# A change to a kernel

A Trainium2 kernel in Tile. Each change is traced through the code before it is run; then its result is given, and at the end why.

## The inputs

From the reference program:

~~~python
D_MODEL = 1024
BATCH = 1
SEQ = 512
DEPTH = 2
GRID_W = 64
CTX_LEN = 256
EPS = 1e-6
FOURIER_HEADS = 4
FOURIER_HEAD_DIM = D_MODEL // 8
FOURIER_WIDTH = FOURIER_HEADS * FOURIER_HEAD_DIM
HEAD_DIM = 64
N_Q_HEADS = (D_MODEL // 2) // HEAD_DIM
N_KV_HEADS = 2
GQA_GROUP = N_Q_HEADS // N_KV_HEADS
ATTN_WIDTH = N_Q_HEADS * HEAD_DIM
KV_WIDTH = N_KV_HEADS * HEAD_DIM
Q_END = FOURIER_WIDTH + ATTN_WIDTH
IN_WIDTH = Q_END + 2 * KV_WIDTH
MIX_WIDTH = FOURIER_WIDTH + ATTN_WIDTH
WINDOW = 128
BLOCK = 128
ROPE_THETA = 10000.0
POOL_WINDOWS = (2, 4, 8, 16)
POOL_GROUP = D_MODEL // len(POOL_WINDOWS)
FFN_HIDDEN = ((-(-8 * D_MODEL // 3)) + 255) // 256 * 256
N_EVEN = (DEPTH + 1) // 2
N_ODD = DEPTH // 2
kernel_name = "hybrid_fourier_window_pool_dit"
_drawn_inputs = setup_inputs
def setup_inputs(seed: int = 0) -> dict:
    key = jax.random.key(seed)
    ks = jax.random.split(key, 18)
    f32 = jnp.float32
    def nrm(k, shape, s=1.0):
        return s * jax.random.normal(k, shape, f32)
    return {
        'x': nrm(ks[0], (BATCH, SEQ, D_MODEL)),
        'c': nrm(ks[1], (BATCH, D_MODEL)),
        'ctx': nrm(ks[2], (BATCH, CTX_LEN, D_MODEL)),
        'c_ctx': nrm(ks[3], (D_MODEL,)),
        'ada_w': nrm(ks[4], (DEPTH, D_MODEL, 6 * D_MODEL), 0.5 * D_MODEL ** -0.5),
        'ada_b': nrm(ks[5], (DEPTH, 6 * D_MODEL), 0.02),
        'norm_mix_g': 1.0 + nrm(ks[6], (DEPTH, D_MODEL), 0.05),
        'norm_ffn_g': 1.0 + nrm(ks[7], (DEPTH, D_MODEL), 0.05),
        'mix_in_w': nrm(ks[8], (N_EVEN, D_MODEL, IN_WIDTH), D_MODEL ** -0.5),
        'mix_out_w': nrm(ks[9], (N_EVEN, MIX_WIDTH, D_MODEL), MIX_WIDTH ** -0.5),
        'attn_sink': nrm(ks[10], (N_EVEN, N_Q_HEADS), 0.5),
        'pool_w': nrm(ks[11], (N_ODD, len(POOL_WINDOWS), POOL_GROUP, POOL_GROUP), POOL_GROUP ** -0.5),
        'pool_scale': 1.0 + nrm(ks[12], (N_ODD, D_MODEL), 0.1),
        'ffn_w1': nrm(ks[13], (DEPTH, D_MODEL, FFN_HIDDEN), D_MODEL ** -0.5),
        'ffn_w3': nrm(ks[14], (DEPTH, D_MODEL, FFN_HIDDEN), D_MODEL ** -0.5),
        'ffn_w2': nrm(ks[15], (DEPTH, FFN_HIDDEN, D_MODEL), FFN_HIDDEN ** -0.5),
        'final_g': 1.0 + nrm(ks[16], (D_MODEL,), 0.05),
    }
def setup_inputs(seed=0):
    import zlib
    import numpy as np
    out = dict(_drawn_inputs(seed))
    spreads = {}
    factors = {'ctx': 3.798, 'norm_mix_g': 3.625, 'norm_ffn_g': 2.669, 'attn_sink': 8.0}
    for name, (base, spread) in spreads.items():
        noise = np.random.default_rng([zlib.crc32(name.encode()), seed]).standard_normal(out[name].shape)
        drawn = base * np.exp(spread * noise) if base else spread * noise
        out[name] = __import__('jax').numpy.asarray(drawn.astype(out[name].dtype))
    for name, factor in factors.items():
        out[name] = (out[name] * factor).astype(out[name].dtype)
    return out
~~~

## The kernel

This version passes the check below. Parts that the changes do not touch are left out, as marked.

~~~python
from contextlib import ExitStack
import concourse.bass as bass
import concourse.tile as tile
from concourse import mybir
from concourse.masks import make_identity
from concourse._compat import with_exitstack
F32 = mybir.dt.float32
F32R = mybir.dt.float32r
BF16 = mybir.dt.bfloat16
AF = mybir.ActivationFunctionType
ALU = mybir.AluOpType
AX = mybir.AxisListType
PSUM = bass.MemoryType.PSUM
P = 128
T = 512
L = 256
KT = 8
D = 1024
NHID = 22
GROUPS = [(0, 8), (8, 8), (16, 6)]
QUARTERED = (frozenset(range(6, NHID)), frozenset(range(4, NHID)))
NA = 16
EPS = 1e-6
WINS = (2, 4, 8, 16)
NEG = -1e38
# ... lines 26 to 50 left out
):
    nc = tc.nc
    cp = ctx.enter_context(tc.tile_pool(name="cp", bufs=1))
    wp_ = ctx.enter_context(tc.tile_pool(name="wp", bufs=3))
    pb = ctx.enter_context(tc.tile_pool(name="pb", bufs=2))
    mm = ctx.enter_context(tc.tile_pool(name="mm", bufs=3, space=PSUM))
    fl = ctx.enter_context(tc.tile_pool(name="fl", bufs=1, space=PSUM))
    wide = ExitStack()
    ss = wide.enter_context(tc.tile_pool(name="ss", bufs=2, space=PSUM))
    def act(out, in_, func=AF.Copy, **kw):
        return nc.scalar.activation(out=out, in_=in_, func=func, **kw)
    DVE, ACT, PE = mybir.EngineType.DVE, mybir.EngineType.Activation, mybir.EngineType.PE
    def last(engine):
        return next(q for q in reversed(nc.cur_bb.bb.instructions) if q.engine == engine)
    def pinned(engine, f, *a):
        with tc.issue_after(last(engine)):
            f(*a)
    def f32(ap):
        return ap.bitcast(F32)
    def big(name):
        return pb.tile([P, 4, T], F32R, tag="b8", bufs=4, name=name)
    def pick(pool, tag):
        return pb if tag == "tmp" else pool
    cond_sb = cp.tile([P, KT, 2], F32, name="cond_sb")
    nc.sync.dma_start(out=cond_sb, in_=cond)
    h = cp.tile([P, KT, T], F32, name="h")
    for i, j in ((0, 2), (2, 4), (4, 6), (6, 8)):
        nc.sync.dma_start(out=h[:, i:j, :], in_=xT[:, i:j, :])
    adaB_sb = cp.tile([P, 2, 48], F32, name="adaB_sb")
    g_sb = cp.tile([P, 6, KT], F32, name="g_sb")
    sink_sb = cp.tile([P, 8], F32, name="sink_sb")
    ones = cp.tile([P, P], F32, name="ones")
    nc.vector.memset(ones, 1.0)
    eps = cp.tile([P, 1], F32, name="eps")
    nc.vector.memset(eps, EPS)
    ident = cp.tile([P, P], F32, name="ident")
    make_identity(nc, ident)
    identb = cp.tile([P, P], BF16, name="identb")
    nc.vector.tensor_copy(identb, ident)
    mask_f = wp_.tile([P, 2, P], F32, tag="whi", bufs=3, name="mask_f")
    nc.vector.memset(mask_f, 0.0)
    nc.gpsimd.affine_select(out=mask_f[:, 0, :], in_=mask_f[:, 0, :], pattern=[[1, P]],
                            compare_op=ALU.is_ge, fill=NEG, base=0, channel_multiplier=-1)
    nc.gpsimd.affine_select(out=mask_f[:, 1, :], in_=mask_f[:, 1, :], pattern=[[-1, P]],
                            compare_op=ALU.is_ge, fill=NEG, base=0, channel_multiplier=1)
    mask = cp.tile([P, 2, P], BF16, name="mask")
    nc.vector.tensor_copy(mask, mask_f)
    nsink = cp.tile([P, 8], F32, name="nsink")
    condB = cp.tile([P, D], F32, name="condB")
    def raw_tile(n, name):
        return wp_.tile([P, n], F32, tag="raw", bufs=4, name=name)
    alt = {"pool": None}
    class Stream:
        def __init__(self, units, LD=4, LS=2):
            self.units, self.LD, self.LS, self.raw, self.ready, self.used = units, LD, LS, [], [], 0
            self.whole, self.slots = {i for i, u in enumerate(units) if len(u) > 2}, 0
        def load(self, n):
            while len(self.raw) < min(n, len(self.units)):
                src, m = self.units[len(self.raw)][:2]
                self.raw.append(raw_tile(m, "w_r"))
                nc.sync.dma_start(out=self.raw[-1], in_=src)
        def fill(self, used):
            while len(self.ready) < min(used + self.LS, len(self.units)):
                k = len(self.ready)
                if k in self.whole:
                    break
                self.load(k + 1)
                self.ready.append(self.split(self.raw[k]))
            self.load(used + self.LD)
        def split(self, src):
            n = src.shape[-1]
            hi, lo = self.slots_for(n)
            act(hi, src)
            nc.vector.tensor_tensor(lo, src, f32(hi), op=ALU.subtract)
            return hi, lo
        def slots_for(self, n):
            pool, t = (wp_, "") if alt["pool"] is None or self.slots % 2 == 0 else (alt["pool"], "2")
            self.slots += 1
            return [pool.tile([P, n], F32R, tag=w + t, bufs=3, name=m) for w, m in (("whi", "w_h"), ("wlo", "w_l"))]
        def take(self, n):
            k = len(self.ready)
            self.load(k + n)
            self.ready += [None] * n
            return self.raw[k:k + n]
        def skip(self, n):
            self.used += n
            self.load(self.used + self.LD)
        def get(self):
            self.used += 1
            self.fill(self.used)
            return self.ready[self.used - 1]
        def peek(self, n):
            self.load(self.used + n + 1)
            return self.raw[self.used + n]
    def passes(acc, w, m, start, stop, shared=False):
        (wh, wl), (mh, ml) = w, m
        nc.tensor.matmul(acc, wh, mh, start=start, stop=False, skip_group_check=shared)
        nc.tensor.matmul(acc, wl, mh, start=False, stop=False, skip_group_check=shared)
        nc.tensor.matmul(acc, wh, ml, start=False, stop=stop, skip_group_check=shared)
    def ada_load(src, alloc):
        units = []
        for u in range(4):
            units.append(alloc())
            nc.sync.dma_start(out=units[-1], in_=src[:, 2 * u:2 * u + 2, :].rearrange("p k c -> p (k c)"))
        return units
    def ada_cols(rows, ps2, nt, ncond):
        for t in range(nt):
            nc.tensor.transpose(ps2[:, t * P:(t + 1) * P], rows[:, t * P:(t + 1) * P], ident)
        red = cp.tile([P, nt, ncond], F32, tag=f"adared{nt}", bufs=2, name="red")
        v = ps2.rearrange("p (t g c) -> p t c g", t=nt, g=4, c=32)[:, :, 0:ncond, :]
        nc.vector.tensor_reduce(out=red, in_=v, op=ALU.add, axis=AX.X)
        return red
    ada = [cp.tile([P, 48], F32, name=f"ada{l}") for l in range(2)]
    class AdaCols:
        def __init__(self, blocks):
            self.tasks = [(l, t) for l, t0 in blocks for t in range(t0, t0 + 8)]
            self.raw, self.done, self.alone = [], 0, False
        def load(self, n):
            while len(self.raw) < min(n, len(self.tasks)):
                l, t = self.tasks[len(self.raw)]
                self.raw.append(pf.tile([P, 1024], F32, tag="adar", bufs=1, name="ada_r") if self.alone
                                else raw_tile(1024, "ada_r"))
                nc.sync.dma_start(out=self.raw[-1], in_=adaR[48 * l + t])
        def step(self, ahead=1):
            if self.done == len(self.tasks):
                return
            self.load(self.done + 1)
            (l, t), r = self.tasks[self.done], self.raw[self.done]
            nc.vector.scalar_tensor_tensor(out=r, in0=r, scalar=1.0, in1=condB, op0=ALU.mult, op1=ALU.mult,
                                           accum_out=ada[l][:, t:t + 1])
            self.done += 1
            if t % 8 == 7:
                c = slice(t - 7, t + 1)
                nc.vector.tensor_tensor(ada[l][:, c], ada[l][:, c], adaB_sb[:, l, c], op=ALU.add)
            self.load(self.done + ahead)
    class Norm:
        def __init__(self, pool, n, warm_at=1, sq=("tmp", 8, "tmp", 8), eng=None, direct=1, pool_at=()):
            self.pool_at = pool_at
            self.pool, self.n, self.warm_at, self.sq, self.eng = pool, n, warm_at, sq, eng
            self.nacc, self.parts = KT - direct, []
        def add(self, kt, src):
            sq, n = self.sq, self.n
            tag, bufs = sq[:2] if kt else sq[2:]
            s = pick(self.pool, tag).tile([P, n], F32, tag=tag, bufs=bufs, name="sq")
            if kt in self.pool_at:
                nc.gpsimd.tensor_tensor(s, src, src, op=ALU.mult)
            else:
                act(s, src, AF.Square)
            if kt == self.warm_at:
                warm = cp.tile([P, 1], F32, tag="warm", bufs=2, name="warm")
                act(warm, s[:, 0:1], AF.Sqrt)
            if kt == 0 or kt >= self.nacc:
                self.parts.append(s)
            else:
                (self.eng or nc.vector).tensor_tensor(self.parts[0], self.parts[0], s, op=ALU.add)
        def rstd_cols(self, ps=None):
            if ps is None:
                ps = mm.tile([P, 512], F32, tag="mm", name="nrm_ps")
            nb = self.n // P
            for m, src_ in enumerate(self.parts):
                for b in range(nb):
                    nc.tensor.matmul(ps[:, b:b + 1], src_[:, b * P:(b + 1) * P], ones[:, 0:1],
                                     start=(m == 0 and b == 0), stop=(m == len(self.parts) - 1 and b == nb - 1))
            std = cp.tile([P, nb], F32, tag="stdc", bufs=2, name="std")
            act(std, ps[:, 0:nb], AF.Sqrt, scale=1.0 / D, bias=eps)
            rs = cp.tile([P, nb], F32, tag="stdc", bufs=2, name="rs")
            nc.vector.reciprocal(out=rs, in_=std)
            return rs
        def rstd_short(self):
            rs = self.rstd_cols()
            bc = mm.tile([P, 512], F32, tag="mm", name="bc_ps")
            for b in range(self.n // P):
                nc.tensor.matmul(bc[:, b * P:(b + 1) * P], rs[:, b:b + 1].broadcast_to([P, P]), ident, start=True,
                                 stop=True)
            return bc
        def rstd(self, evac=False, banks=None):
            n, nb = self.n, self.n // P
            R = 32 * nb
            ps = banks[0] if banks else mm.tile([P, 512], F32, tag="mm", name="nrm_ps")
# ... lines 230 to 234 left out
            std = cp.tile([P, P], F32, tag="std", bufs=2, name="std")
            act(std[:R], ps[:R, 0:P], AF.Sqrt, scale=1.0 / D, bias=eps[:R])
            rs = cp.tile([P, P], F32, tag="std", bufs=2, name="rs")
            nc.vector.reciprocal(out=rs[:R], in_=std[:R])
            bc = banks[1] if banks else mm.tile([P, 512], F32, tag="mm", name="bc_ps")
# ... lines 240 to 244 left out
            rstd = self.pool.tile([P, n], F32, tag="Uh" if n == T else "gr", bufs=1, name="rstd")
            act(rstd, bc[:, :n])
            return rstd
    class Lead:
        def __init__(self, l, A, alloc, wb):
            self.l, self.A, self.alloc, self.hs = l, A, alloc, []
            self.wb = [wb[:, 0:P], wb[:, P:2 * P]]
        def shift(self, m, raw):
            for k in range(KT):
                b, r = ada[self.l][:, 24 + k:25 + k], raw[:, k * P:(k + 1) * P]
                if k == 0:
                    nc.vector.tensor_scalar_mul(self.wb[m], r, b)
                else:
                    nc.vector.scalar_tensor_tensor(out=self.wb[m], in0=r, scalar=b, in1=self.wb[m], op0=ALU.mult,
                                                   op1=ALU.add)
        def add(self, kt):
            hi, lo = self.alloc(kt, 0), self.alloc(kt, 1)
            scaled(h[:, kt, :], self.A[:, kt:kt + 1], hi, lo)
            self.hs.append((hi, lo))
        def product(self):
# ... lines 265 to 267 left out
            self.hp = ss.tile([P, 1024], F32, tag="s", name="h_ps")
# ... lines 269 to 273 left out
            ps = mm.tile([P, 512], F32, tag="mm", name="sh_ps")
            for m in range(2):
                nc.tensor.matmul(ps[:, m:m + 1], self.wb[m], ones[:, 0:1], start=True, stop=True)
            b = cp.tile([P, 2], F32, tag="lb", bufs=1, name="lb")
            act(b, ps[:, 0:2])
            self.b = b
        def result(self, rstd, sf):
            rb = sf("rb")
            act(rb, rstd)
            z1 = sf("z1")
            nc.vector.tensor_tensor(z1, self.hp[:, 0:512], rb, op=ALU.mult)
            si = sf("si")
            act(si, z1, AF.Silu, bias=self.b[:, 0:1])
            z3 = sf("z3")
            nc.vector.tensor_tensor(z3, self.hp[:, 512:1024], rb, op=ALU.mult)
            av = sf("av")
            nc.vector.scalar_tensor_tensor(out=av, in0=z3, scalar=self.b[:, 1:2], in1=si, op0=ALU.add, op1=ALU.mult)
            return av
    def scaled(h_, a, hi, lo):
        act(hi, h_, scale=a)
        nc.vector.scalar_tensor_tensor(out=lo, in0=h_, scalar=a, in1=f32(hi), op0=ALU.mult, op1=ALU.subtract)
    def norm_apply(pool, src, n, rstd, A, B, hi, lo, late=None, u=None):
        if u is None:
            u = pb.tile([P, n], F32, tag="tmp", bufs=8, name="nrm_u")
        nc.vector.scalar_tensor_tensor(out=u, in0=src, scalar=A, in1=rstd, op0=ALU.mult, op1=ALU.mult)
        act(hi, u, AF.Identity, bias=B)
        if late:
            late()
        def low():
            nc.vector.scalar_tensor_tensor(out=lo, in0=u, scalar=B, in1=f32(hi), op0=ALU.add, op1=ALU.subtract)
        if late is None:
            low()
        return low
    def scale_cols(l, t0, gi, name):
        a = cp.tile([P, KT], F32, name=name)
        nc.vector.scalar_tensor_tensor(out=a, in0=ada[l][:, t0:t0 + KT], scalar=1.0, in1=g_sb[:, gi, :],
                                       op0=ALU.add, op1=ALU.mult)
        return a
    def ffn_units(l):
        u = []
        for gi, (j0, nj) in enumerate(GROUPS):
            for j in range(j0, j0 + nj):
                whole = (True,) if j in QUARTERED[l] else ()
                u += [(w1[l, j], 1024) + whole, (w3[l, j], 1024) + whole]
            u += [(w2a[l, gi, dt] if gi < 2 else w2b[l, dt], nj * P) for dt in range(KT)]
        return u
    def wo_unit(dt, half):
        return wo[dt][:, half * 512:half * 512 + 512], 512
    ws = Stream([(wf[i], 1024) for i in range(4)] + [wo_unit(dt, half) for half in range(2) for dt in range(KT)]
                + ffn_units(0) + [(wp[0], 1024), (wp[1], 1024)] + ffn_units(1))
    with ExitStack() as es:
        pa = es.enter_context(tc.tile_pool(name="pa", bufs=1))
        pt = es.enter_context(tc.tile_pool(name="pt", bufs=2))
        def sl(name, n=512, dt=F32, tag="tmp", bufs=8):
            return pick(pt, tag).tile([P, n], dt, tag=tag, bufs=bufs, name=name)
        condS = sl("condS", n=256, tag="gr", bufs=1).rearrange("p (k c) -> p k c", k=KT)
        nc.vector.memset(condS, 0.0)
        act(condS[:, :, 0:2], cond_sb, AF.Silu)
        warm = cp.tile([P, 1], F32, tag="warm", bufs=2, name="warm")
        act(warm, condS[:, 0, 0:1], AF.Sqrt, scale=0.0)
        nx = Norm(pt, T, warm_at=None, direct=3, pool_at=(1, 4))
        for k in range(KT):
            nx.add(k, h[:, k, :])
        xn = []
        s1 = ss.tile([P, 1024], F32, tag="s", name="s_kv")
        s2 = ss.tile([P, 1024], F32, tag="s", name="s_cx")
        rstd_x = nx.rstd(evac=True)
        ctx_sb = [sl("ctx_sb", tag="ft", bufs=4) for _ in range(4)]
        ctx_v = [ctx_sb[k // 2][:, (k % 2) * L:(k % 2 + 1) * L] for k in range(KT)]
        XH, XL = [[big(n) for _ in range(2)] for n in ("XH", "XL")]
        perm_sb = pa.tile([P, P], F32, name="perm_sb")
        St = sl("St", tag="Ul", bufs=1)
        misc = s2[:, 512:1024]
        mcols, nu = [], [0]
        def unit():
            nu[0] += 1
            return raw_tile(512, "ada_q") if nu[0] % 3 == 0 else sl("ada_q", tag="q", bufs=8)
        adau = []
        def ada_rows(units, ps, n):
            for u, r in enumerate(units):
                for k in range(2):
                    kt = 2 * u + k
                    g = kt % 4
                    nc.tensor.matmul(ps[32 * g:32 * g + 32, :], condS[:, kt, :], r[:, k * n:(k + 1) * n],
                                     start=(kt < 4), stop=(kt >= 4), tile_position=(0, 32 * g))
        def mod_rows(kt):
            ada_rows(adau[kt], misc[:, 0:256], 256)
            rows = sl("rows", n=256)
            act(rows, misc[:, 0:256])
            return rows
        def mod_cols(kt, rows):
            red = ada_cols(rows, misc[:, 256:512], 2, 2)
            m = cp.tile([P, 2, 2], F32, name=f"mcol{kt}")
            b = adaB_sb[:, 0, kt:kt + 9:8]
            nc.vector.tensor_tensor(m, red, b.unsqueeze(2).broadcast_to([P, 2, 2]), op=ALU.add)
            a = cp.tile([P, 2], F32, name=f"acol{kt}")
            nc.vector.tensor_scalar(a, m[:, 1, :], 1.0, g_sb[:, 0, kt:kt + 1], op0=ALU.add, op1=ALU.mult)
            mcols.append((a, m))
        wkv = []
        war = []
        def load_kt(kt):
            raw = sl("wa_r", n=774, tag="d3", bufs=8)[:, 0:768]
            adau.append(ada_load(adaP[kt], unit))
            if kt == 0:
                nc.sync.dma_start(out=adaB_sb, in_=adaB)
                nc.sync.dma_start(out=g_sb, in_=gains)
            nc.sync.dma_start(out=raw, in_=wa[kt])
            war.append(raw)
        wsp = []
        def split_w(kt):
            raw = war[kt]
            wh = wp_.tile([P, 512], F32R, tag="whi", bufs=3, name="wa_h")
            act(wh, raw[:, 0:512])
            wl = wp_.tile([P, 512], F32R, tag="wlo", bufs=3, name="wa_l")
            nc.vector.tensor_tensor(wl, raw[:, 0:512], f32(wh), op=ALU.subtract)
            if kt % 2 == 0:
                wkv.append([sl("wkv", n=640, dt=F32R, tag="p", bufs=10) for _ in range(2)])
            kh, kl = [t[:, (kt % 2) * 256:(kt % 2) * 256 + 256] for t in wkv[-1]]
            act(kh, raw[:, 512:768])
            nc.vector.tensor_tensor(kl, raw[:, 512:768], f32(kh), op=ALU.subtract)
            wsp.append((wh, wl, kh, kl))
        def prep_x(kt):
            a, m = mcols[kt]
            xh, xl = XH[kt // 4][:, kt % 4, :], XL[kt // 4][:, kt % 4, :]
            norm_apply(pt, h[:, kt, :], T, rstd_x, a[:, 0:1], m[:, 0, 0:1], xh, xl)
            xn.append((xh, xl))
        def project_x(kt, tiles):
            wh, wl, kh, kl = wsp[kt]
            for j in tiles:
                if j < 2:
                    w = (kh[:, j * P:(j + 1) * P], kl[:, j * P:(j + 1) * P])
                else:
                    w = (wh[:, (j - 2) * P:(j - 1) * P], wl[:, (j - 2) * P:(j - 1) * P])
                passes(accs[j], w, xn[kt], kt == 0, kt == KT - 1)
        cn = []
        def prep_ctx(kt):
            a, m = mcols[kt]
            c = sl("cn", dt=F32R, tag="gf"[kt % 2], bufs=(2, 4)[kt % 2])
            ch, cl = c[:, 0:L], c[:, L:2 * L]
            norm_apply(pt, ctx_v[kt], L, rstd_c, a[:, 1:2], m[:, 0, 1:2], ch, cl)
            cn.append((ch, cl))
        def project_ctx(kt):
            for j in range(2):
                c0 = (kt % 2) * 256 + j * P
                w = [t[:, c0:c0 + P] for t in wkv[kt // 2]]
                passes(s2[:, j * L:(j + 1) * L], w, cn[kt], kt == 0 and j == 0, kt == KT - 1 and j == 1)
        dh, dl = [], []
        def dft_constants():
            for c0, n in ((0, 772), (772, 774)):
                dr = raw_tile(n, "dft_r")
                nc.sync.dma_start(out=dr, in_=dft[:, c0:c0 + n])
                a = sl("dh", n=774, dt=F32R, tag="d3", bufs=8)
                act(a[:, :n], dr)
                b = sl("dl", n=774, dt=F32R, tag="d3", bufs=8)
                nc.vector.tensor_tensor(b[:, :n], dr, f32(a[:, :n]), op=ALU.subtract)
                dh.append(a)
                dl.append(b)
# ... lines 431 to 443 left out
        accs += [mm.tile([P, 512], F32, tag="mm", name=f"q_ps{j}") for j in range(3)]
        accs.append(fl.tile([P, 512], F32, tag="fl", name="q_ps3"))
# ... lines 446 to 479 left out
        KH = [sl(f"KH{i}", n=774, dt=F32R, tag="d3", bufs=8) for i in range(2)]
        KL = [sl(f"KL{i}", n=774, dt=F32R, tag="d3", bufs=8) for i in range(2)]
        QS = [sl(f"QS{i}", dt=F32R, tag="q", bufs=8) for i in range(8)]
        VS = pa.tile([P, 6, 2, 64], F32, name="VS")
        def take(src, sw):
            r0 = sl("r_0", n=640, tag="p", bufs=10)[:, 0:512]
            act(r0, src)
            return r0, sw
        def swap(r0, sw):
            nc.tensor.matmul(sw, perm_sb, r0, start=True, stop=True)
            t1 = sl("r_t1")
            nc.gpsimd.tensor_tensor(t1, r0, Ct, op=ALU.mult)
            return t1, sw
        def rot(t1, sw):
            t2 = sl("r_t2")
            nc.vector.tensor_tensor(t2, sw, St, op=ALU.mult)
            r = sl("r_r")
            nc.vector.tensor_tensor(r, t1, t2, op=ALU.add)
            return r
        def split_k(src, c0, n):
            for kv in range(2):
                a, b = slice(64 * kv, 64 * kv + 64), slice(64 - 64 * kv, 128 - 64 * kv)
                act(KH[kv][a, c0:c0 + n], src[a, :])
                nc.vector.tensor_tensor(KL[kv][a, c0:c0 + n], src[a, :], f32(KH[kv][a, c0:c0 + n]), op=ALU.subtract)
                act(KH[kv][b, c0:c0 + n], src[a, :])
                act(KL[kv][b, c0:c0 + n], f32(KL[kv][a, c0:c0 + n]))
        def split_q(j, r):
            for kv in range(2):
                a, b = slice(64 * kv, 64 * kv + 64), slice(64 - 64 * kv, 128 - 64 * kv)
                q = QS[4 * kv + j]
                act(q[a, :], r[a, :])
                nc.vector.tensor_tensor(q[b, :], r[a, :], f32(q[a, :]), op=ALU.subtract)
        def values(c, v, vp):
            n = v.shape[-1] // P
            for b in range(n):
                nc.tensor.transpose(vp[:, b * P:(b + 1) * P], v[:, b * P:(b + 1) * P], ident)
            act(VS[:, c:c + n, :, :].rearrange("p b k d -> p (b k d)"), vp)
# ... lines 517 to 536 left out
        def dcon(t, c0, n, rows=P):
            return (dh[t][:rows, c0:c0 + n], dl[t][:rows, c0:c0 + n])
        CD, SD = dcon(0, 0, P), dcon(0, P, P)
        CE = [dcon(0, 256 + 258 * i, 258) for i in range(2)]
        SO = [dcon(1, 258 * i, 258) for i in range(2)]
        RW = dcon(1, 516, 258, rows=2)
        us = []
        def fourier_in(i):
            w = ws.get()
            fp = fl.tile([P, 512], F32, tag="fl", name="f_ps")
            for kt in range(KT):
                s_ = slice(kt * P, (kt + 1) * P)
                passes(fp, (w[0][:, s_], w[1][:, s_]), xn[kt], kt == 0, kt == KT - 1)
                if kt == KT - 1:
                    us.append(sl("f_sb", tag="f", bufs=4))
                    act(us[-1], fp)
                yield
        def fourier_dft(i):
            f = us[i]
            U = sl("U", n=514, tag="ft", bufs=4)
# ... lines 557 to 565 left out
            gp = fl.tile([P, 512], F32, tag="fl", name="g_ps")
# ... lines 567 to 574 left out
            ep = fl.tile([P, 512], F32, tag="fl", name="e_ps")
# ... lines 576 to 587 left out
            op = fl.tile([P, 512], F32, tag="fl", name="o_ps")
# ... lines 589 to 597 left out
        def blocks(i):
            return [b for b in (i - 1, i, i + 1) if 0 <= b < 4]
        def scores(i, jp, s_, st):
# ... lines 601 to 606 left out
            sp = ss.tile([P, 1024], F32, tag="s", name="s_ps")
# ... lines 608 to 623 left out
        def recip(jp, nm, sm):
            d4 = sl("d4", n=4, tag="d4", bufs=2)
            nc.vector.tensor_tensor(d4.rearrange("p (k j) -> p k j", k=2), nm.rearrange("p (k j) -> p k j", k=2),
                                    sink_sb.rearrange("p (k j) -> p k j", k=2)[:, :, 2 * jp:2 * jp + 2], op=ALU.add)
            e4 = sl("e4", n=4, tag="e4", bufs=2)
            act(e4, d4, AF.Exp)
            s4 = sl("s4", n=4, tag="s4", bufs=2)
            nc.vector.tensor_tensor(s4, sm, e4, op=ALU.add)
            r4 = sl("r4", n=4, tag="r4", bufs=4)
            nc.vector.reciprocal(out=r4, in_=s4)
            return r4
        def attn_out(i, jp, st):
            kbs = blocks(i) + [4, 5]
            N = len(kbs)
            nm, sm, Ps = st
            def turn(n):
                tp = mm.tile([P, 512], F32, tag="mm", name="t_ps")
                for c in range(4):
                    nc.tensor.transpose(tp[:, c * P:(c + 1) * P], Ps[c][:, n * P:(n + 1) * P], ident)
                th = sl("th")
                act(th, tp)
                return th
            ops = mm.tile([P, 512], F32, tag="mm", name="pv_ps")
# ... lines 647 to 672 left out
        def mix_part(dt, half, mh, ml):
            w = ws.get()
            acc = (fl if half == 0 else mm).tile([P, 512], F32, tag="fl" if half == 0 else "mm", name="mo_ps")
            for k in range(4):
                s_ = slice(k * P, (k + 1) * P)
                passes(acc, (w[0][:, s_], w[1][:, s_]), (mh[:, k, :], ml[:, k, :]), k == 0, k == 3)
                if k == 3:
                    nc.vector.scalar_tensor_tensor(out=h[:, dt, :], in0=acc, scalar=ada[0][:, 16 + dt:17 + dt],
                                                   in1=h[:, dt, :], op0=ALU.mult, op1=ALU.add)
                yield
        def inputs():
            for n in range(4):
                yield from fourier_in(n)
        def dfts():
            for n in range(4):
                yield from fourier_dft(n)
        def mixes():
            for dt in range(KT):
                yield from mix_part(dt, 0, YH, YL)
        f_in, f_dft, f_mix = inputs(), dfts(), mixes()
        def run(gen, n):
            for _ in range(n):
                next(gen, None)
        def stats():
            return sl("nm", n=4, tag="nm", bufs=4), sl("sm", n=4, tag="sm", bufs=4), [None] * 4
# ... lines 698 to 705 left out
        vp = ss.tile([P, 1024], F32, tag="s", name="v_ps")
# ... lines 707 to 709 left out
        units = [(i, jp) for i in range(4) for jp in range(2)]
        st = stats()
        for s_ in range(4):
# ... lines 713 to 716 left out
            if s_ == 1:
                q3 = swap(q3[0], mm.tile([P, 512], F32, tag="mm", name="sw_ps"))
# ... lines 719 to 721 left out
        ADA, DFT, MIX = (2, 2, 2, 2, 4, 4, 4, 4), (0, 5, 5, 6, 0, 0, 0, 0), (0, 0, 0, 0, 9, 9, 8, 6)
        def fill(u, n, N):
            def due(c):
                return c[u] * (n + 1) // N - c[u] * n // N
            if u == 0:
                run(f_in, 2)
            run(f_dft, due(DFT))
            run(f_mix, due(MIX))
            for _ in range(due(ADA)):
                pinned(DVE, acol.step)
        for u, (i, jp) in enumerate(units):
# ... lines 733 to 740 left out
            if u == 0:
                run(f_in, 32)
                YH, YL, OH, OL = [big(n) for n in ("YH", "YL", "OH", "OL")]
# ... lines 744 to 746 left out
        while acol.done < len(acol.tasks):
            acol.step()
        nrm = Norm(pt, T, eng=nc.gpsimd, direct=2)
        Af = scale_cols(0, 32, 2, "Af0")
        lead = Lead(0, Af, lambda kt, m: sl("hA", n=(512, 640)[m], dt=F32R, tag="qp"[m], bufs=(8, 10)[m])[:, 0:512],
                    sl("wb", tag="g", bufs=2))
        for dt in range(KT):
            for _ in mix_part(dt, 1, OH, OL):
                pass
            nrm.add(dt, h[:, dt, :])
            lead.add(dt)
        rstd = nrm.rstd()
        lead.product()
    pf = ctx.enter_context(tc.tile_pool(name="pf", bufs=2))
    stage = ExitStack()
    pq = bh = bl = None
    alt["pool"] = pf
    def sf(name, n=512, dt=F32, tag="tmp", bufs=8):
        return pick(pf, tag).tile([P, n], dt, tag=tag, bufs=bufs, name=name)
    acol1 = AdaCols([(0, 40)] + [(1, 8 * k) for k in range(6)])
    class Quarters:
        def __init__(self, pool, l, hn, us):
            self.pool, self.hn, self.us = pool, hn, us
            self.B = ada[l][:, 24:32]
            self.dB = cp.tile([P, 4], F32, name="dB")
            nc.vector.tensor_tensor(self.dB, self.B[:, 4:8], self.B[:, 0:4], op=ALU.subtract)
            self.t, self.f, self.ahead, self.work = {}, {}, [], []
        def pieces(self):
            for n in (3, 1, 2, 4):
                f = self.f[n] = self.pool.tile([P, 4, 256], F32, tag="s", bufs=2, name="t_f")
                for k in range(4):
                    ua, ub, o = self.us[k], self.us[k + 4], f[:, k, :]
                    if n == 1:
                        nc.vector.tensor_tensor(o, ua[:, 256:512], ua[:, 0:256], op=ALU.subtract)
                    else:
                        src = ub[:, 0:256] if n == 4 else ub[:, 256:512]
                        other = ua[:, 256:512] if n == 3 else self.f[n // 2][:, k, :]
# ... lines 784 to 786 left out
                hi = self.pool.tile([P, 4, 256], F32R, tag="t", bufs=8, name="t_h")
                act(hi, f)
                lo = self.pool.tile([P, 4, 256], F32R, tag="t", bufs=8, name="t_l")
                nc.vector.tensor_tensor(lo, f, f32(hi), op=ALU.subtract)
                self.t[n] = (hi, lo)
                yield
        def low(self, hi, lo, src, dram):
            act(hi, src)
            act(lo, f32(hi), scale=-1.0)
            nc.gpsimd.dma_start(out=lo, in_=dram, accum_op=ALU.add)
            return hi, lo
        def prepare(self):
# ... lines 799 to 803 left out
            s12 = self.pool.tile([P, 1024], F32, tag="s", bufs=2, name="s_f")
# ... lines 805 to 808 left out
            s34 = self.pool.tile([P, 1024], F32, tag="s", bufs=2, name="s_f")
            nc.vector.tensor_tensor(s34[:, 0:512], r1[:, 0:512], r3[:, 0:512], op=ALU.subtract)
            nc.vector.tensor_tensor(s34[:, 512:1024], r1[:, 512:1024], s12[:, 512:1024], op=ALU.subtract)
            hi, lo = [self.pool.tile([P, 512], F32R, tag="a22" + t, bufs=2, name="w_" + t) for t in "hl"]
            n["a22"] = self.low(hi, lo, r3[:, 512:1024], d3[:, 512:1024])
            n["s34"] = ws.split(s34)
            yield
        def step(self, i):
            if i == 0:
                self.work.append(self.prepare())
            next(self.work[0])
            if i == 2:
                self.work.pop(0)
        def moving(self, n, k):
            if n[0] == "t":
                return [x[:, k, :] for x in self.t[int(n[1])]]
            kt, c = k + (4 if n[1] == "2" else 0), slice(0, 256) if n[2] == "1" else slice(256, 512)
            return [x[:, c] for x in self.hn[kt]]
        def product(self, acc, w, c0, m, start=False):
            for k in range(4):
                s_ = slice(c0 + k * P, c0 + k * P + P)
                passes(acc, [x[:, s_] for x in w], self.moving(m, k), start and k == 0, k == 3, True)
        def run(self, left):
            w = self.ahead.pop(0)
            ws.skip(2)
            r = [self.ps.tile([P, 256], F32, tag=f"q{q}", bufs=1, name="h_ps") for q in range(4)]
# ... lines 835 to 850 left out
            if left > 0:
                self.step(2)
            if left > 1:
                self.step(0)
            self.product(r[2], w["s34"], 512, "b22")
            nc.vector.tensor_tensor(y[:, q1], x[:, q1], r[2], op=ALU.add)
            act(si[:, q1], y[:, q1], AF.Silu)
            self.product(r[3], w["a22"], 0, "t4")
            nc.vector.tensor_tensor(c[:, q0], x[:, q1], r[3], op=ALU.add)
            av = sf("av")
            nc.vector.tensor_tensor(av, si, c, op=ALU.mult)
            return av
    def ffn(l, rstd, A, lead, each=None, then=None):
        nonlocal ss
        phase = ExitStack()
        pool = phase.enter_context(tc.tile_pool(name="pt8", bufs=1, reuse_waits="tile"))
        nrm = Norm(pf, T)
        hn, late, us = [], [], []
        quartered = sorted(QUARTERED[l])
        for kt in range(KT):
            if kt % 4 == 0:
                HH, HL = big("hnh"), big("hnl")
            hh, hl = HH[:, kt % 4, :], HL[:, kt % 4, :]
            us.append(sf("nrm_u", tag="a", bufs=NA) if quartered else None)
            late.append(norm_apply(pf, h[:, kt, :], T, rstd, A[:, kt:kt + 1], ada[l][:, 24 + kt:25 + kt], hh, hl,
                                   late[-1] if late else (lambda: None), us[-1]))
            hn.append((hh, hl))
        late[-1]()
        if quartered:
            quarters = Quarters(pool, l, hn, us)
            pieces = quarters.pieces()
        order, narrow = ExitStack(), ExitStack()
        if quartered:
            order.enter_context(tc.manual_schedule(engines={PE}))
        for gi, (j0, nj) in enumerate(GROUPS):
            a = []
            for j in range(j0, j0 + nj):
                if j == 0:
                    av = lead.result(rstd, sf)
                elif j in quartered:
                    if j == quartered[0]:
                        wide.close()
                        quarters.ps = narrow.enter_context(tc.tile_pool(name="sq", bufs=1, space=PSUM,
                                                                        reuse_waits="tile"))
                    av = quarters.run(j0 + nj - 1 - j)
                else:
                    wA, wB = ws.get(), ws.get()
                    hp = ss.tile([P, 1024], F32, tag="s", name="h_ps")
                    for kt in range(KT):
                        s_ = slice(kt * P, (kt + 1) * P)
                        for m, w in enumerate((wA, wB)):
                            passes(hp[:, m * 512:(m + 1) * 512], (w[0][:, s_], w[1][:, s_]), hn[kt], kt == 0,
                                   kt == KT - 1)
                    si = sf("si")
                    act(si, hp[:, 0:512], AF.Silu)
                    av = sf("av")
                    nc.vector.tensor_tensor(av, si, hp[:, 512:1024], op=ALU.mult)
                ah, al = sf("ah", dt=F32R, tag="a", bufs=NA), sf("al", dt=F32R, tag="a", bufs=NA)
                act(ah, av)
                nc.vector.tensor_tensor(al, av, f32(ah), op=ALU.subtract)
                a.append((ah, al))
                if quartered and j < quartered[0]:
                    for _ in range((0, 1, 2, 1, 0, 0)[j]):
                        next(pieces)
                    if j + 1 == quartered[0]:
                        for i in (0, 1, 2, 0):
                            quarters.step(i)
                if l == 0 and j > 0:
                    acol1.alone = j + 1 >= quartered[0]
                    for _ in range(2 if 2 < j < quartered[0] else 1):
                        acol1.step()
            if gi == len(GROUPS) - 1:
                phase.close()
                if then:
                    then()
            for dt in range(KT):
                wh, wl = ws.get()
                if j0 + nj in quartered and dt >= KT - 3:
                    for i in ((0,), (1,), (2, 0))[dt - KT + 3]:
                        quarters.step(i)
                acc = mm.tile([P, 512], F32, tag="mm", name="w2_ps")
                for j in range(nj):
                    s_ = slice(j * P, (j + 1) * P)
                    passes(acc, (wh[:, s_], wl[:, s_]), a[j], j == 0, j == nj - 1)
                nc.vector.scalar_tensor_tensor(out=h[:, dt, :], in0=acc, scalar=ada[l][:, 40 + dt:41 + dt],
                                               in1=h[:, dt, :], op0=ALU.mult, op1=ALU.add)
                if l == 0 and gi < 2:
                    for n in range(2):
                        acol1.alone = n == 1 or dt == KT - 1
                        acol1.step()
                if gi == len(GROUPS) - 1:
                    nrm.add(dt, h[:, dt, :])
                    if each:
                        each(dt)
        order.close()
        if quartered:
            narrow.close()
            ss = wide.enter_context(tc.tile_pool(name="ss", bufs=2, space=PSUM, reuse_waits="tile"))
        return nrm
    xs, A1, PX = [], [], []
    def pool_stage():
        nonlocal pq, bh, bl
        pq = stage.enter_context(tc.tile_pool(name="pq", bufs=1, reuse_waits="tile"))
        bh = pq.tile([P, 4, 536], F32R, tag="bh", bufs=1, name="bh")
        bl = pq.tile([P, 4, 40], F32R, tag="bl", bufs=1, name="bl")
    def pool_band_load(g):
        br = raw_tile(536, "band_r")
        nc.sync.dma_start(out=br, in_=band[:, 536 * g:536 * g + 536])
        act(bh[:, g, :], br)
        for c, o in ((0, 0), (8, 384)):
            nc.vector.tensor_tensor(bl[:, g, c:c + 8], br[:, o:o + 8], f32(bh[:, g, o:o + 8]), op=ALU.subtract)
    pw, shift = [], []
    def pool_shift(u):
        raw = ws.peek(2)
# ... lines 965 to 975 left out
    def pool_in(kt):
        if kt == 0:
            A1.append(scale_cols(1, 8, 1, "Am1"))
        if kt % 4 == 0:
            PX.append((big("pxh"), big("pxl")))
        xs.append([t[:, kt % 4, :] for t in PX[-1]])
        scaled(h[:, kt, :], A1[0][:, kt:kt + 1], *xs[-1])
        if kt < 4:
            pool_band_load(kt)
        if kt in (5, 6):
            pool_shift(kt - 5)
    nrm = ffn(0, rstd, Af, lead, pool_in, pool_stage)
    rs_c = nrm.rstd_cols()
    G1 = cp.tile([P, KT], F32, name="G1")
    nc.vector.tensor_tensor(G1, ada[1][:, 16:24], g_sb[:, 5, :], op=ALU.mult)
    nrm = Norm(pq, T, sq=("sq", 4, "sqa", 1), eng=nc.gpsimd, direct=4)
    spans = ((0, 0, 256, 0, 0, 0), (3, 256, 512, 136, 504, 8), (1, 120, 264, 392, 0, 0), (2, 248, 392, 392, 0, 0))
    def pool_z(g):
# ... lines 994 to 996 left out
        zp = ss.tile([P, 1024], F32, tag="s", name="z_ps")
        zs = []
        for half in range(2):
# ... lines 1000 to 1006 left out
            zh, zl = [pq.tile([P, 512], F32R, tag="z", bufs=10, name=n) for n in ("zh", "zl")]
# ... lines 1008 to 1017 left out
    def pool_band(g, zs):
        for t in range(2):
            dt = 2 * g + t
            acc = mm.tile([P, 512], F32, tag="mm", name="pl_ps")
# ... lines 1022 to 1034 left out
    for u in range(2):
        ps = mm.tile([P, 512], F32, tag="mm", name="wsh_ps")
        nc.tensor.matmul(ps, ones, shift[u], start=True, stop=True)
        shift[u] = pq.tile([P, 512], F32, tag="shift", bufs=2, name="shift")
# ... lines 1039 to 1054 left out
def _host_layout(i):
# ... lines 1056 to 1058 left out
    def kt_major(a):
        return c_(a.reshape(-1, P, a.shape[-1]).transpose(1, 0, 2))
    def unit(a):
        k, m = a.shape
        return c_(a.reshape(k // P, P, m // P, P).transpose(2, 1, 0, 3)).reshape(m // P, P, k)
    def cols(a):
        return c_(a.reshape(-1, P).T)
# ... lines 1066 to 1115 left out
        lo, hi = np.clip(t - w_ // 2, 0, T), np.clip(t + w_ // 2, 0, T)
# ... lines 1117 to 1121 left out
def kernel(**inputs):
# ... lines 1123 to 1130 left out
    for name, a in host.items():
        arrays[f"in_{name}_dram"] = a
        args.append(nc.dram_tensor(f"in_{name}_dram", a.shape, _mybir.dt.from_np(a.dtype), kind="ExternalInput").ap())
    args.append(nc.dram_tensor("out_0_dram", (KT, P, T), _mybir.dt.from_np(_np.dtype("float32")),
# ... lines 1135 to 1141 left out
~~~

## The check

Each version is built for the chip and then run in the instruction-level simulator with its race detector on. The run must end, and the outputs must be finite and agree with the reference within bounds. A version can fail by a data race, a semaphore race, a deadlock, NaN or inf, wrong values, a read of memory that it has not written, or a refusal by the build. The simulator fills memory that was never written with NaN and refuses most reads of bytes that still belong to an earlier tile. Tile gives a tile its slot at its first write; tiles of one tag take their slots in the order in which the code first writes them, while other ready work may be reordered; a deadlock over slots is found when the kernel is built.

## Change 1, to the kernel above

~~~diff
--- before.py
+++ after.py
@@ -69,8 +69,6 @@
         return ap.bitcast(F32)
     def big(name):
         return pb.tile([P, 4, T], F32R, tag="b8", bufs=4, name=name)
-    def pick(pool, tag):
-        return pb if tag == "tmp" else pool
     cond_sb = cp.tile([P, KT, 2], F32, name="cond_sb")
     nc.sync.dma_start(out=cond_sb, in_=cond)
     h = cp.tile([P, KT, T], F32, name="h")
@@ -103,30 +101,36 @@
     class Stream:
         def __init__(self, units, LD=4, LS=2):
             self.units, self.LD, self.LS, self.raw, self.ready, self.used = units, LD, LS, [], [], 0
-            self.whole, self.slots = {i for i, u in enumerate(units) if len(u) > 2}, 0
+            self.whole, self.slots = {i for i, u in enumerate(units) if u[2:] == ("whole",)}, 0
+            self.alone = {i for i, u in enumerate(units) if u[2:] == ("alone",)}
         def load(self, n):
             while len(self.raw) < min(n, len(self.units)):
                 src, m = self.units[len(self.raw)][:2]
+                if len(self.raw) in self.alone:
+                    self.raw.append(None)
+                    continue
                 self.raw.append(raw_tile(m, "w_r"))
                 nc.sync.dma_start(out=self.raw[-1], in_=src)
         def fill(self, used):
-            while len(self.ready) < min(used + self.LS, len(self.units)):
+            while len(self.ready) < len(self.units):
                 k = len(self.ready)
-                if k in self.whole:
+                if k in self.whole or k >= used + self.LS + (k in self.alone):
                     break
                 self.load(k + 1)
-                self.ready.append(self.split(self.raw[k]))
+                self.ready.append(self.split(self.raw[k]) if k not in self.alone else self.by_dma(self.units[k]))
             self.load(used + self.LD)
+        def by_dma(self, unit):
+            hi, lo = self.slots_for(unit[1])
+            nc.gpsimd.dma_start(out=hi, in_=unit[0])
+            act(lo, f32(hi), scale=-1.0)
+            nc.gpsimd.dma_start(out=lo, in_=unit[0], accum_op=ALU.add)
+            return hi, lo
         def split(self, src):
             n = src.shape[-1]
             hi, lo = self.slots_for(n)
             act(hi, src)
             nc.vector.tensor_tensor(lo, src, f32(hi), op=ALU.subtract)
             return hi, lo
-        def slots_for(self, n):
-            pool, t = (wp_, "") if alt["pool"] is None or self.slots % 2 == 0 else (alt["pool"], "2")
-            self.slots += 1
-            return [pool.tile([P, n], F32R, tag=w + t, bufs=3, name=m) for w, m in (("whi", "w_h"), ("wlo", "w_l"))]
         def take(self, n):
             k = len(self.ready)
             self.load(k + n)
@@ -142,6 +146,10 @@
         def peek(self, n):
             self.load(self.used + n + 1)
             return self.raw[self.used + n]
+        def slots_for(self, n):
+            pool, t = (wp_, "") if alt["pool"] is None or self.slots % 2 == 0 else (alt["pool"], "2")
+            self.slots += 1
+            return [pool.tile([P, n], F32R, tag=w + t, bufs=3, name=m) for w, m in (("whi", "w_h"), ("wlo", "w_l"))]
     def passes(acc, w, m, start, stop, shared=False):
         (wh, wl), (mh, ml) = w, m
         nc.tensor.matmul(acc, wh, mh, start=start, stop=False, skip_group_check=shared)
@@ -168,7 +176,7 @@
         def load(self, n):
             while len(self.raw) < min(n, len(self.tasks)):
                 l, t = self.tasks[len(self.raw)]
-                self.raw.append(pf.tile([P, 1024], F32, tag="adar", bufs=1, name="ada_r") if self.alone
+                self.raw.append(pf.tile([P, 1024], F32, tag="adar", bufs=2, name="ada_r") if self.alone
                                 else raw_tile(1024, "ada_r"))
                 nc.sync.dma_start(out=self.raw[-1], in_=adaR[48 * l + t])
         def step(self, ahead=1):
@@ -182,7 +190,7 @@
             if t % 8 == 7:
                 c = slice(t - 7, t + 1)
                 nc.vector.tensor_tensor(ada[l][:, c], ada[l][:, c], adaB_sb[:, l, c], op=ALU.add)
-            self.load(self.done + ahead)
+            self.load(self.done + ahead + self.alone)
     class Norm:
         def __init__(self, pool, n, warm_at=1, sq=("tmp", 8, "tmp", 8), eng=None, direct=1, pool_at=()):
             self.pool_at = pool_at
@@ -191,7 +199,7 @@
         def add(self, kt, src):
             sq, n = self.sq, self.n
             tag, bufs = sq[:2] if kt else sq[2:]
-            s = pick(self.pool, tag).tile([P, n], F32, tag=tag, bufs=bufs, name="sq")
+            s = self.pool.tile([P, n], F32, tag=tag, bufs=bufs, name="sq")
             if kt in self.pool_at:
                 nc.gpsimd.tensor_tensor(s, src, src, op=ALU.mult)
             else:
@@ -294,7 +302,7 @@
         nc.vector.scalar_tensor_tensor(out=lo, in0=h_, scalar=a, in1=f32(hi), op0=ALU.mult, op1=ALU.subtract)
     def norm_apply(pool, src, n, rstd, A, B, hi, lo, late=None, u=None):
         if u is None:
-            u = pb.tile([P, n], F32, tag="tmp", bufs=8, name="nrm_u")
+            u = pool.tile([P, n], F32, tag="tmp", bufs=8, name="nrm_u")
         nc.vector.scalar_tensor_tensor(out=u, in0=src, scalar=A, in1=rstd, op0=ALU.mult, op1=ALU.mult)
         act(hi, u, AF.Identity, bias=B)
         if late:
@@ -313,9 +321,9 @@
         u = []
         for gi, (j0, nj) in enumerate(GROUPS):
             for j in range(j0, j0 + nj):
-                whole = (True,) if j in QUARTERED[l] else ()
+                whole = ("whole",) if j in QUARTERED[l] else ()
                 u += [(w1[l, j], 1024) + whole, (w3[l, j], 1024) + whole]
-            u += [(w2a[l, gi, dt] if gi < 2 else w2b[l, dt], nj * P) for dt in range(KT)]
+            u += [(w2a[l, gi, dt] if gi < 2 else w2b[l, dt], nj * P) + (() if l else ("alone",)) for dt in range(KT)]
         return u
     def wo_unit(dt, half):
         return wo[dt][:, half * 512:half * 512 + 512], 512
@@ -325,7 +333,7 @@
         pa = es.enter_context(tc.tile_pool(name="pa", bufs=1))
         pt = es.enter_context(tc.tile_pool(name="pt", bufs=2))
         def sl(name, n=512, dt=F32, tag="tmp", bufs=8):
-            return pick(pt, tag).tile([P, n], dt, tag=tag, bufs=bufs, name=name)
+            return pt.tile([P, n], dt, tag=tag, bufs=bufs, name=name)
         condS = sl("condS", n=256, tag="gr", bufs=1).rearrange("p (k c) -> p k c", k=KT)
         nc.vector.memset(condS, 0.0)
         act(condS[:, :, 0:2], cond_sb, AF.Silu)
@@ -761,8 +769,8 @@
     stage = ExitStack()
     pq = bh = bl = None
     alt["pool"] = pf
-    def sf(name, n=512, dt=F32, tag="tmp", bufs=8):
-        return pick(pf, tag).tile([P, n], dt, tag=tag, bufs=bufs, name=name)
+    def sf(name, n=512, dt=F32, tag="tmp", bufs=6):
+        return pf.tile([P, n], dt, tag=tag, bufs=bufs, name=name)
     acol1 = AdaCols([(0, 40)] + [(1, 8 * k) for k in range(6)])
     class Quarters:
         def __init__(self, pool, l, hn, us):
@@ -864,7 +872,7 @@
         nonlocal ss
         phase = ExitStack()
         pool = phase.enter_context(tc.tile_pool(name="pt8", bufs=1, reuse_waits="tile"))
-        nrm = Norm(pf, T)
+        nrm = Norm(pf, T, sq=("tmp", 6, "tmp", 6))
         hn, late, us = [], [], []
         quartered = sorted(QUARTERED[l])
         for kt in range(KT):
@@ -915,10 +923,11 @@
                     if j + 1 == quartered[0]:
                         for i in (0, 1, 2, 0):
                             quarters.step(i)
-                if l == 0 and j > 0:
-                    acol1.alone = j + 1 >= quartered[0]
-                    for _ in range(2 if 2 < j < quartered[0] else 1):
-                        acol1.step()
+                if j > 0:
+                    acol1.alone = l == 1 or j + 1 >= quartered[0]
+                    for _ in range(2 if (j == 6 if l else j < quartered[0]) else 1):
+                        if l or acol1.done < 48:
+                            acol1.step()
             if gi == len(GROUPS) - 1:
                 phase.close()
                 if then:
@@ -935,8 +944,7 @@
                 nc.vector.scalar_tensor_tensor(out=h[:, dt, :], in0=acc, scalar=ada[l][:, 40 + dt:41 + dt],
                                                in1=h[:, dt, :], op0=ALU.mult, op1=ALU.add)
                 if l == 0 and gi < 2:
-                    for n in range(2):
-                        acol1.alone = n == 1 or dt == KT - 1
+                    for n in range(2 if dt % 3 == 2 or dt == 0 else 1):
                         acol1.step()
                 if gi == len(GROUPS) - 1:
                     nrm.add(dt, h[:, dt, :])
~~~

### Trace

**Step 1. Hunks, in order.**
- `pick` is removed. Tag "tmp" no longer lives in `pb` for every caller.
- `Stream` gets a set `alone`. `load` appends `None` for those units, `fill` has a new bound, `by_dma` is new, and `slots_for` is moved unchanged. Tags whi/wlo/whi2/wlo2 and the Pool DMA queue are touched.
- `AdaCols.load`: tag adar goes from 1 to 2 bufs. `step` loads `ahead + self.alone`.
- `Norm.add` and `norm_apply` take tmp from their own pool.
- `ffn_units`: markers become strings, and layer 0's w2 units get "alone".
- `sl` takes tmp from `pt` (8 bufs). `sf` takes it from `pf` (6 bufs).
- `Norm(pf, T)` in `ffn` uses 6 bufs.
- The `acol1` step counts in `ffn` change, and some tasks move to layer 1.

**Step 2. Space.** A tmp slot is 512 x 4 = 2048 bytes per partition. In the first stage `pb` loses 8 x 2048 = 16384 and `pt` gains 16384. In the later stages `pb` loses 16384, `pf` gains 6 x 2048 = 12288, and adar adds one slot of 1024 x 4 = 4096. The net is 0 in both, so neither stage grows.

**Step 3. Does a tmp tile outlive `pt`?** `nrm.parts` are read by matmuls inside `nrm.rstd()`, which is called before the `with` block ends. `lead.hs` uses tags q and p, and `wb` uses tag g; none of them moved. In `ffn`, `norm_apply` receives `us[-1]` with tag "a", since `quartered` is non-empty for both layers. The 8-buf "tmp" request on `pf` is therefore not reached there. No printed tmp tile crosses the close.

**Step 4. Are six tmp slots enough?** `lead.result` holds at most rb, z1, si, z3 and av, which is five. The ordinary hidden block holds si and av. In the last group `nrm.parts[0]` stays live while each square is added, and `parts[1]` is the last square: two long-lived tiles. `Quarters.run` is partly left out; its printed end names x, y, si, c and av, and nothing printed exceeds six.

**Step 5. Are the modulation columns ready in layer 0?** The tasks are 7 blocks x 8 = 56. Tasks 0..7 give `ada[0]` columns 40..47, tasks 8..47 give `ada[1]` columns 0..39, and tasks 48..55 give `ada[1]` columns 40..47.
- Group 0, j=1..5: two steps each, 10. j=6,7: one each, total 12. The eight columns needed by `ada[l][:, 40 + dt:41 + dt]` are done, with the bias added at t=47.
- w2 of group 0: dt=0,2,5 do two, the other five do one. 11 more, total 23.
- j=8..15: 8, total 31. w2 of group 1: 11, total 42.
- j=16..21: 6, total 48, exactly the guard `acol1.done < 48`.

Step 48 handles task 47, which is t=39, so `t % 8 == 7` fires and adds the last bias for columns 32..39. `pool_in` reads columns 8..15, `G1` reads 16..23, and layer 1 needs 24..39. All are written before the first read. The margin is zero, but the count closes.

**Step 6. Layer 1.** The steps are j=1..5: 5, j=6: 2, j=7: 1, which is 8 and total 56. The gate columns 40..47 are complete, with bias, before w2 of group 0 reads `ada[1][:, 40]`. Later calls return at `self.done == len(self.tasks)`.

**Step 7. Do two adar slots suffice for the deeper prefetch?** At j=4 `alone` is False; `done` becomes 8 and task 8 sits in a raw tile. At j=5 `alone` is True: the first step consumes task 8 and `load(11)` brings tasks 9 and 10 into two slots. The next step consumes 9 and `load(12)` puts task 11 in that slot. A middle trip is the same: the new tile replaces the one just read. At the end of layer 0, `load(50)` leaves tasks 48 and 49 in `pf`, which stays open. Layer 1's first step frees the slot of 48. No circular wait arises.

**Step 8. Raw slots (4).** At j=5 units 32..35 may be asked for while task 8 still holds one slot, five requests for four slots. The multiply that frees task 8 needs only its own tile and `condB`; the `take` of 32 and 33 also frees slots. Neither depends on unit 35, so progress exists. Afterwards ada loads leave this tag, and w2 of layer 0 puts nothing in it.

**Step 9. Does `None` in `raw` reach a reader?** `fill` evaluates `self.split(self.raw[k])` only when `k not in self.alone`. `take` happens at whole units: unit 32 starts j=6, and w2 of group 0 is 36..43. At dt=5 `used` is 42; k=43 is below 42+2+1, so `ready` reaches 44 and stops at the whole unit. `quarters.step(0)` then takes `raw[44:46]`, which are real. `peek(2)` at dt=5 and dt=6 of group 2 points at U+8 and U+9, the two wp units, also real. At dt=0 the takes for j=6 and 7 have filled 32..35, and `get` returns entry 36.

**Step 10. Operand slots.** Alone units are made one further ahead, so four pairs can be live. `slots_for` alternates between two pools of three, and a first alone unit comes only after `alt["pool"] = pf`. Pairs 36..39 take two in each pool. Unit 40 may wait for a pair that j=7 used, whose matmuls stand earlier in PE order under `manual_schedule`. The pairs from `ws.split(s34)` at dt=7 are read in run(8), after w2; with unit 43 they stay below six. The ring cannot close on itself.

**Step 11. Is `by_dma` legal and correct?** Both DMAs are on `nc.gpsimd`. The Trainium skill's DMA page says a float32r destination always casts, and that cast and accumulate belong to SWDGE; both fit. The accumulating transfer must not meet another write of its bytes. Here `act(lo, f32(hi), scale=-1.0)` reads hi after its DMA and writes lo before the second one; each is a tile dependency guarded by a completion semaphore. The result is src - hi, the arithmetic of `low`. Question: does the casting copy round hi? If it copied all bits, the matmul could give wrong values. The page calls the transfer a cast, which is what `act(hi, src)` does; how the bits are rounded the Trainium skill does not say. This is the residual doubt.

**Step 12. Left-out lines.** `Quarters.run`, `prepare`, `product`, `pool_shift`, `pool_z` and others are partly unseen; a remaining use of `pick` or a seventh tmp tile there cannot be judged.

**Step 13. Weighing.** Space is neutral, the counts reach 8, 48 and 56 exactly where needed, and the rings advance. The riskiest new access is the casting DMA into hi followed by the accumulate into lo, closed by `act(lo, f32(hi), scale=-1.0)` between them on tracked tiles. The forecast is a pass, with wrong values from the rounding of hi as the main alternative.

Verdict before the run: it passes the check (chance of passing: 77 in 100).

### Result

The version passed the check.

## Why change 1 passed

A near version read memory that it had not written, or went out of bounds:

~~~text
RuntimeError: Attempt to read data for sbuf tensor ada1_107 (id: 20) accessed memory that's uninitialized
~~~

From that version to this one:

~~~diff
--- before.py
+++ after.py
@@ -924,7 +924,7 @@
                         for i in (0, 1, 2, 0):
                             quarters.step(i)
-                if l == 0 and j > 0 or l == 1 and j > quartered[0]:
+                if j > 0:
                     acol1.alone = l == 1 or j + 1 >= quartered[0]
-                    for _ in range(2 if j < quartered[0] else 1):
+                    for _ in range(2 if (j == 6 if l else j < quartered[0]) else 1):
                         if l or acol1.done < 48:
                             acol1.step()
~~~

The change spreads the 56 tasks of `acol1` thinly, and it can most easily break at the last block: `ada[1]` columns 40..47, which the w2 loop reads as `ada[l][:, 40 + dt:41 + dt]`.

In layer 0 the steps give 12, 23, 31, 42 and 48, where `acol1.done < 48` also stops them. Tasks 48..55 are left for layer 1, before w2 of group 0. `range(2 if (j == 6 if l else j < quartered[0]) else 1)` under `if j > 0` gives 5 (j=1..5), 2 (j=6) and 1 (j=7), which is 8. Task 55 is t=47, so `t % 8 == 7` also adds the bias to all eight columns.

The near version has the same layer 0 count. In layer 1 it demands `j > quartered[0]`, with `quartered[0]` equal to 4, so only j=5, 6 and 7 step, once each. It stands at 51 when w2 of group 0 begins: columns 40..42 hold sums without bias, and 43..47 are not yet written, since their steps come only with j=8 and later. The message names `ada1_107` as uninitialized; the likely read is column 43 at dt=3.

The deciding rule comes from the message and the code: a column's write must stand in the code before its read, because Tile orders accesses but adds no missing producer.

The trace in hindsight. The forecast was right. Step 6 decided it, with step 5: 48 tasks in layer 0, then 5 + 2 + 1 = 8, recounted and correct.

Step 8 is false in "the `take` of 32 and 33 also frees slots": `take` only loads and returns raw tiles; their later reads free the slots, partly in left-out `prepare`. Steps 4, 8 and 10 rest in part on left-out lines of `run` and `prepare`. The pass settles that the slots do not deadlock in the build, and that the DMA split of step 11 gives values within the simulator's bounds. How the casting DMA rounds on the chip stays open (not run).

To carry over. When background work that fills columns is redistributed over loop trips, count the steps per layer up to the first read of each column, with that layer's own `quartered[0]`, and include the step that adds the bias.
